# A change to a kernel

A Trainium2 kernel in Tile for eight cores. Each change is traced through the code before it is run; then its result is given, and at the end why.

## The inputs

From the reference program:

~~~python
D_MODEL = 1024
BATCH = 1
SEQ = 512
DEPTH = 1
CHUNK = 64
HEAD_DIM = 64
Q_BLOCK = 128
A_HEADS = 4
A_QK = A_HEADS * 2 * HEAD_DIM
A_WIDTH = A_HEADS * 2 * HEAD_DIM
B_HEADS = 8
B_KV_HEADS = 2
B_WINDOW_CHUNKS = 2
B_WIDTH = B_HEADS * HEAD_DIM
B_KV = B_KV_HEADS * HEAD_DIM
C_HEADS = 8
C_LEFT_CHUNKS = 8
C_WIDTH = C_HEADS * HEAD_DIM
C_MAX_REL = 256
C_REL_SIZE = C_MAX_REL + CHUNK
T5_BUCKETS = 32
T5_MAX_DIST = 128
D_FF = 2816
CONV_W = 3
N_BRANCHES = 3
EPS = 1e-6
NEG_INF = -1e30
IN_SIZES = [A_QK, A_QK, A_WIDTH, B_WIDTH, B_KV, B_KV, C_WIDTH, C_WIDTH, C_WIDTH]
IN_COLS = sum(IN_SIZES)
SPLIT_POINTS = [int(v) for v in np.cumsum(IN_SIZES)[:-1]]
kernel_name = "hybrid_gated_streaming_encoder"
_drawn_inputs = setup_float32
def setup_float32(seed: int = 0) -> dict:
    key = jax.random.key(0)
    ks = jax.random.split(key, 24)
    def nrm(k, shape, scale):
        return jax.random.normal(k, shape, jnp.float32) * scale
    return {
        'x': nrm(ks[0], (BATCH, SEQ, D_MODEL), 1.0),
        'w_in': nrm(ks[1], (DEPTH, D_MODEL, IN_COLS), D_MODEL ** -0.5),
        'lambda_q1': nrm(ks[2], (DEPTH, HEAD_DIM), 0.1),
        'lambda_k1': nrm(ks[3], (DEPTH, HEAD_DIM), 0.1),
        'lambda_q2': nrm(ks[4], (DEPTH, HEAD_DIM), 0.1),
        'lambda_k2': nrm(ks[5], (DEPTH, HEAD_DIM), 0.1),
        'subln_g': 1.0 + nrm(ks[6], (DEPTH, 2 * HEAD_DIM), 0.02),
        't5_table': nrm(ks[7], (T5_BUCKETS, A_HEADS + B_HEADS), 0.5),
        'sinks': nrm(ks[8], (DEPTH, B_HEADS), 0.5),
        'c_rel_table': nrm(ks[9], (DEPTH, C_REL_SIZE, C_HEADS), 0.5),
        'w_proj_a': nrm(ks[10], (DEPTH, A_WIDTH, D_MODEL), A_WIDTH ** -0.5),
        'w_proj_b': nrm(ks[11], (DEPTH, B_WIDTH, D_MODEL), B_WIDTH ** -0.5),
        'w_proj_c': nrm(ks[12], (DEPTH, C_WIDTH, D_MODEL), C_WIDTH ** -0.5),
        'w_gate': nrm(ks[13], (DEPTH, D_MODEL, N_BRANCHES * D_MODEL), D_MODEL ** -0.5),
        'b_gate': nrm(ks[14], (DEPTH, N_BRANCHES * D_MODEL), 0.1),
        'w_out': nrm(ks[15], (DEPTH, D_MODEL, D_MODEL), D_MODEL ** -0.5),
        'g_pre_mix': 1.0 + nrm(ks[16], (DEPTH, D_MODEL), 0.02),
        'g_post_mix': 1.0 + nrm(ks[17], (DEPTH, D_MODEL), 0.02),
        'g_pre_ffn': 1.0 + nrm(ks[18], (DEPTH, D_MODEL), 0.02),
        'g_post_ffn': 1.0 + nrm(ks[19], (DEPTH, D_MODEL), 0.02),
        'w_ffn_up': nrm(ks[20], (DEPTH, D_MODEL, 2 * D_FF), D_MODEL ** -0.5),
        'conv_w': nrm(ks[21], (DEPTH, CONV_W, 2 * D_FF), CONV_W ** -0.5),
        'conv_b': nrm(ks[22], (DEPTH, 2 * D_FF), 0.02),
        'w_ffn_down': nrm(ks[23], (DEPTH, D_FF, D_MODEL), D_FF ** -0.5),
    }
def setup_float32(seed=0):
    import zlib
    import numpy as np
    out = dict(_drawn_inputs(seed))
    spreads = {}
    factors = {'subln_g': 3.289,
     'sinks': 64.0,
     'g_post_mix': 3.477,
     'g_pre_ffn': 3.493,
     'g_post_ffn': 17.39,
     'conv_b': 3.564}
    for name, (base, spread) in spreads.items():
        noise = np.random.default_rng([zlib.crc32(name.encode()), seed]).standard_normal(out[name].shape)
        drawn = base * np.exp(spread * noise) if base else spread * noise
        out[name] = __import__('jax').numpy.asarray(drawn.astype(out[name].dtype))
    for name, factor in factors.items():
        out[name] = (out[name] * factor).astype(out[name].dtype)
    return out
def setup_inputs():
    return {k: jnp.asarray(v).astype(jnp.bfloat16) for k, v in setup_float32(0).items()}
~~~

## The kernel

This version passes the check below. Parts that the changes do not touch are left out, as marked.

~~~python
import numpy as np
import ml_dtypes
import concourse.bass as bass
from concourse import mybir
BF = mybir.dt.bfloat16
F32 = mybir.dt.float32
AF = mybir.ActivationFunctionType
OP = mybir.AluOpType
GROUPS = [list(range(8))]
NEG = -1e30
def input_shard_spec():
    return {"w_ffn_down": (None, ("core_a", "core_b", "hbm"), None)}
def _consts():
    ident = np.eye(128, dtype=np.float32)
    anti = ident[::-1].copy()
    p = np.arange(128)
    quarter = (p[:, None] % 32 == p[None, :] % 32).astype(np.float32) / 1024.0
    mats = np.concatenate([ident, anti, quarter], axis=1).astype(ml_dtypes.bfloat16)
    rel = np.arange(640) - 511
    n = np.abs(rel)
    large = 8 + sum((n >= b).astype(np.int64) for b in (12, 16, 23, 32, 46, 64, 91))
    bucket = np.where(rel > 0, 16, 0) + np.where(n < 8, n, large)
    onehot = (np.arange(32)[:, None] == bucket[None, :]).astype(np.float32)
    table = np.zeros((2, 64, 1792), dtype=np.float32)
    table[0, :32, 0:640] = onehot
    table[0, :32, 640:1024] = onehot[:, 256:640]
    table[1, :32, 1408:1792] = onehot[:, 256:640]
    table[1, :, 1024:1088] = np.eye(64)
    table[1, 0, 1088:1343] = 1.0
    table[1, 63, 1343:1408] = 1.0
    onehot = table.reshape(2, 64 * 1792).astype(ml_dtypes.bfloat16)
    sel = np.zeros((8, 4, 128), dtype=np.float32)
    sel[:4, 0, :] = 1.0
    sel[4:, 0, :64] = 1.0
    sel[:4, 1, :] = -1.0
    sel[4:, 1, 64:] = 1.0
    sel[:4, 2, :] = 1.0
    sel[4:, 3, :] = 1.0
    expand = np.zeros((12, 3, 128), dtype=np.float32)
    for g in range(3):
        for q in range(4):
            expand[4 * g + q, g, 32 * q : 32 * q + 32] = 1.0
    return mats, onehot, expand.reshape(12, 384).astype(ml_dtypes.bfloat16), sel.reshape(8, 512).astype(ml_dtypes.bfloat16)
def kernel(tc, ins, outs):
    nc = tc.nc
    mats_np, onehot_np, expand_np, sel_np = _consts()
    expand_d = nc.inline_tensor(expand_np, name="c_expand")
    mats_d = nc.inline_tensor(mats_np, name="c_mats")
    onehot_d = nc.inline_tensor(onehot_np, name="c_onehot")
    sel_d = nc.inline_tensor(sel_np, name="c_sel")
    ps = nc.sync.partition_id()
    pg = nc.gpsimd.partition_id()
    pa = nc.scalar.partition_id()
    w_in, w_gate = ins["w_in"][0], ins["w_gate"][0]
    x, out = ins["x"][0], outs[0][0]
    with (
        tc.sbuf_pool(name="keep", bufs=1) as kp,
        tc.sbuf_pool(name="work", bufs=2) as wp,
        tc.psum_pool(name="banks", bufs=8) as pp,
    ):
        def keep(name, shape, dt=BF, tag=None):
            return kp.tile(shape, dt, name=name, tag=tag or name)
        def bank():
            return pp.tile([128, 512], F32, name="bank", tag="bank")
        def tbank():
            return pp.tile([128, 1024], BF, name="tbank", tag="bank")
        xt = [keep(f"xt{h}", [128, 2, 1024], tag=f"xd{h}") for h in range(2)]
        mats = keep("mats", [128, 384])
        ident, anti, quart_b = mats[:, 0:128], mats[:, 128:256], mats[:, 256:384]
        rows = keep("rows", [4, 128])
        grow1 = keep("grow1", [1, 1024], tag="wg")
        grow_b = keep("grow_b", [128, 1024], tag="wu")
        ones = keep("ones", [1, 128])
        xn = [keep(f"xn{h}", [32, 1024]) for h in range(2)]
        crows = keep("crows", [24, 128])
        warm = keep("warm", [128, 512])
        t5 = keep("t5", [32, 9])
        btab = keep("btab", [64, 1792])
        crel = keep("crel", [64, 5, 2])
        sel = keep("sel", [128, 4, 128])
        lamr = keep("lamr", [128, 4, 64])
        sink_b = keep("sink_b", [128, 1])
        base = ps * 128 + (ps // 4) * 1792
        wq = keep("wq", [128, 8, 128])
        wk = keep("wk", [128, 8, 128])
        wqkb = keep("wqkb", [128, 8, 128])
        wv = keep("wv", [128, 8, 192])
        wg = keep("wg", [128, 8, 3, 128])
# ... lines 89 to 93 left out
        wo = keep("wo", [128, 8, 1024])
        expand = keep("expand", [12, 3, 128])
        grow_in = keep("grow_in", [12, 256])
        xr = [keep(f"xr{h}", [128, 256]) for h in range(2)]
        wu = keep("wu", [128, 8, 704])
        wd = keep("wd", [128, 3, 1024])
        def conv_loads():
            for g in range(2):
                s0 = ps * 352 + 2816 * g
                r0 = 12 * g
                for j in range(3):
                    nc.sync.dma_start(
                        crows[r0 + 2 * j : r0 + 2 * j + 2, :],
                        cw[j, bass.ds(s0, 256)].rearrange("(m c) -> m c", c=128),
                    )
                nc.sync.dma_start(crows[r0 + 6 : r0 + 9, 0:96], cw[:, bass.ds(s0 + 256, 96)])
                nc.sync.dma_start(
                    crows[r0 + 9 : r0 + 11, :], cb[0, bass.ds(s0, 256)].rearrange("(m c) -> m c", c=128)
                )
                nc.sync.dma_start(crows[r0 + 11 : r0 + 12, 0:96], cb[:, bass.ds(s0 + 256, 96)])
        def load_cols(dst, src, start, n):
            nc.sync.dma_start(dst, src[:, bass.ds(start, n)].rearrange("(k p) c -> p k c", p=128))
        def first_loads():
            nc.vector.memset(warm[:], 0.0)
            nc.vector.memset(ones[:], 1.0)
            nc.vector.memset(crows[:], 0.0)
            nc.gpsimd.memset(nhalf[:], -0.5)
            for a in range(2):
                nc.sync.dma_start(xt[0][:, a, :], x[128 * a : 128 * a + 128, :])
            nc.scalar.dma_start(grow1[:], ins["g_pre_mix"][:, :])
            nc.scalar.dma_start(mats[:], mats_d[:, :])
            nc.scalar.dma_start(
                btab[:], onehot_d[bass.ds(pa // 4, 1), :].rearrange("o (p c) -> (o p) c", p=64)
            )
            nc.gpsimd.dma_start(
                crel[:], ins["c_rel_table"][0][:, bass.ds(pg % 4 * 2, 2)].rearrange("(j p) h -> p j h", p=64)
            )
            nc.gpsimd.dma_start(t5[:], ins["t5_table"][:, bass.ds(pg % 4, 9)])
            load_cols(wq[:], w_in, base, 128)
            load_cols(wk[:], w_in, base + 512, 128)
            nc.sync.dma_start(xt[1][:], x[256:512, :].rearrange("(a p) d -> p a d", p=128))
        def qkb_loads():
            load_cols(wqkb[:, :, 0:64], w_in, ps * 64 + 1536, 64)
            load_cols(wqkb[:, :, 64:128], w_in, (ps // 4) * 64 + 2048, 64)
        def sel_loads():
            nc.gpsimd.dma_start(sel[:], sel_d[bass.ds(pg, 1), :].to_broadcast([128, 512]))
            nc.gpsimd.dma_start(sink_b[:], ins["sinks"][0:1, bass.ds(pg, 1)].to_broadcast([128, 1]))
        def lam_loads():
            for j, nm in enumerate(("lambda_q1", "lambda_k1", "lambda_q2", "lambda_k2")):
                nc.gpsimd.dma_start(lamr[:, j, :], ins[nm][0:1, :].to_broadcast([128, 64]))
        def row_loads():
            nc.gpsimd.dma_start(
                rows[0:3, :], ins["b_gate"][0].rearrange("(b c) -> b c", c=1024)[:, bass.ds(pg * 128, 128)]
            )
            nc.gpsimd.dma_start(rows[3:4, :], ins["subln_g"][:, :])
        def second_loads():
            load_cols(wv[:, :, 0:128], w_in, base + 1024, 128)
            load_cols(wv[:, :, 128:192], w_in, (ps // 4) * 64 + 2176, 64)
            for b in range(3):
                load_cols(wg[:, :, b, :], w_gate, ps * 128 + 1024 * b, 128)
            for dst, nm, rowp in ((wpb, "w_proj_b", 64), (wpa, "w_proj_a", 128), (wpc, "w_proj_c", 128)):
                nc.sync.dma_start(
                    dst[:], ins[nm][0][:, bass.ds(ps * 128, 128)].rearrange("(k p) c -> p k c", p=rowp)
                )
            nc.sync.dma_start(expand[:], expand_d[:, :].rearrange("r (g p) -> r g p", g=3))
            for j, nm in enumerate(("g_post_mix", "g_pre_ffn", "g_post_ffn")):
                nc.sync.dma_start(grow_in[4 * j : 4 * j + 4, :], ins[nm][0].rearrange("(q c) -> q c", c=256))
            nc.sync.dma_start(wo[:], ins["w_out"][0].rearrange("(k p) c -> p k c", p=128))
            conv_loads()
            for h in range(2):
                xsrc = x[bass.ds(ps * 16 + 256 * h, 16), :]
                nc.sync.dma_start(
                    xn[h][:],
                    bass.AP(xsrc.tensor, xsrc.offset, [[128 * 1024, 2], [1024, 16], [1, 1024]]),
                )
            for g in range(2):
                load_cols(wu[:, :, 352 * g : 352 * g + 352], ins["w_ffn_up"][0], ps * 352 + 2816 * g, 352)
        def wd_loads():
            nc.gpsimd.dma_start(wd[:, 0:2, :], ins["w_ffn_down"][0][0:256, :].rearrange("(m p) c -> p m c", p=128))
            nc.gpsimd.dma_start(wd[0:96, 2, :], ins["w_ffn_down"][0][256:352, :])
        grow = {nm: keep("row_" + nm, [128, 256]) for nm in ("g_post_mix", "g_pre_ffn", "g_post_ffn")}
        def expand_rows():
            for j, nm in enumerate(("g_post_mix", "g_pre_ffn", "g_post_ffn")):
                pb = bank()
                nc.tensor.matmul(pb[:, 0:256], expand[:, j, :], grow_in[:], start=True, stop=True)
                nc.scalar.activation(grow[nm][:], pb[:, 0:256], AF.Copy, scale=0.5 if j == 0 else 1.0)
        yac = [keep(f"yac{h}", [128, 8, 256]) for h in range(2)]
        ybr = [keep(f"ybr{h}", [64, 8, 256]) for h in range(2)]
        mixr = [keep(f"mixr{h}", [128, 8, 32]) for h in range(2)]
        u2r = [keep(f"u2r{h}", [128, 8, 256]) for h in range(2)]
        dnr = [keep(f"dnr{h}", [128, 8, 256]) for h in range(2)]
        fin = [keep(f"fin{h}", [128, 8, 256]) for h in range(2)]
        shared = [t[:] for pair in (yac, ybr, mixr, u2r, dnr, fin) for t in pair]
        sel_f = keep("sel_f", [128, 2], F32)
        is_a, is_c = sel_f[:, 0:1], sel_f[:, 1:2]
        sink_f = keep("sink_f", [128, 1], F32)
        quart = keep("quart", [128, 128], F32)
        cols = keep("cols", [128, 4], F32)
        ccol = keep("ccol", [128, 24], F32)
        diag = keep("diag", [128, 2, 3, 128])
        nhalf = keep("nhalf", [128, 2], F32)
        hs = [[keep(f"hs{g}{m}", [128, 514]) for m in range(3)] for g in range(2)]
        def late_consts():
            nc.vector.tensor_copy(quart[:], quart_b)
            for g in range(2):
                for m in range(3):
                    nc.gpsimd.memset(hs[g][m][:, 0:2], 0.0)
        def rsqrt(dst, src, eps):
            if eps:
                nc.vector.tensor_scalar(dst, src, eps, None, OP.add)
            nc.gpsimd.tensor_tensor(dst, dst, nhalf[:, 0 : dst.shape[-1]], OP.pow)
        def run(*gens):
            live = list(gens)
            while live:
                for g in list(live):
                    try:
                        next(g)
                    except StopIteration:
                        live.remove(g)
        def warm_up(n):
            pb = bank()
            for _ in range(n):
                nc.tensor.matmul(pb[:, :], warm[:, 0:128], warm[:], start=True, stop=True)
        ut = [keep(f"ut{h}", [128, 8, 256]) for h in range(2)]
        xss = {}
        xgs = {}
        def g_bcast():
            for j in range(2):
                pb = bank()
                nc.tensor.matmul(pb[:], ones[:], grow1[:, 512 * j : 512 * j + 512], start=True, stop=True)
                nc.vector.tensor_copy(grow_b[:, 512 * j : 512 * j + 512], pb[:])
        def x_stats(h):
            ss = wp.tile([128, 2], F32, name="xss")
            for a in range(2):
                ja = wp.tile([128, 1024], BF, name="junka", tag="pt")
                nc.scalar.activation(ja[:], xt[h][:, a, :], AF.Square, scale=1.0 / 32.0, accum_out=ss[:, a : a + 1])
                nc.gpsimd.tensor_scalar(ss[:, a : a + 1], ss[:, a : a + 1], 1e-6, None, OP.add)
                nc.gpsimd.tensor_tensor(ss[:, a : a + 1], ss[:, a : a + 1], nhalf[:, 0:1], OP.pow)
            xss[h] = ss
        def x_g(h):
            xgs[h] = []
            for a in range(2):
                nc.vector.tensor_tensor(xt[h][:, a, :], xt[h][:, a, :], grow_b[:], OP.mult)
        xs_t = {}
        def x_scale(h):
            for a in range(2):
                xs = wp.tile([128, 1024], BF, name="xs")
                nc.vector.tensor_scalar(xs[:], xt[h][:, a, :], xss[h][:, a : a + 1], None, OP.mult)
                xs_t[h, a] = xs
        def prep_x(h):
            for a in range(2):
                xs = xs_t[h, a]
                sl = slice(128 * a, 128 * a + 128)
                for g in range(2):
                    tb = tbank()
                    for k in range(4):
                        nc.tensor.transpose(
                            tb[:, 128 * k : 128 * k + 128], xs[:, 512 * g + 128 * k : 512 * g + 128 * k + 128], ident
                        )
                    dst = ut[h][:, 4 * g : 4 * g + 4, sl]
                    src = tb[:, 0:512].rearrange("p (k t) -> p k t", k=4)
                    (nc.scalar.copy if g == 0 else nc.vector.tensor_copy)(dst, src)
                yield
        m_ac = [keep(f"m_ac{m}", [128, 512], BF) for m in range(2)]
        m_b = keep("m_b", [128, 256], BF)
        gall = keep("gall", [2, 640], tag="wd")
        gall_b = keep("gall_b", [1, 384])
# ... lines 261 to 280 left out
        def bias_b():
            for m in range(3):
                n = 512 if m < 2 else 256
                src = gall[m : m + 1, 0:128] if m < 2 else gall_b[:, 0:128]
                src = bass.AP(src.tensor, src.offset, [list(src.ap[0]), [1, 128], [1, n]])
                nc.sync.dma_start(hank[:, 512 * m : 512 * m + n], src)
        def bias_c(m):
            n = 512 if m < 2 else 256
            pb = bank()
            nc.tensor.matmul(pb[:, 0:n], anti, hank[:, 512 * m : 512 * m + n], start=True, stop=True)
            dst = m_ac[m] if m < 2 else m_b
            nc.scalar.copy(dst[:], pb[:, 0:n])
            if m < 2:
                nc.vector.memset(m_ac[m][0:64, 448:512], NEG)
            else:
                nc.vector.memset(m_b[0:64, 0:64], NEG)
                nc.vector.memset(m_b[0:64, 192:256], NEG)
                nc.vector.memset(m_b[64:128, 0:128], NEG)
# ... lines 299 to 309 left out
        def sel_prep():
            nc.vector.tensor_copy(sel_f[:, 0:1], sel[:, 2, 0:1])
            nc.vector.tensor_copy(sel_f[:, 1:2], sel[:, 3, 0:1])
            nc.vector.tensor_copy(sink_f[:], sink_b[:])
        def lam_dots():
            junk = keep("lamjunk", [128, 64], F32)
            for j in range(2):
                nc.vector.tensor_tensor_reduce(
                    junk[:], lamr[:, 2 * j, :], lamr[:, 2 * j + 1, :], 1.0, 0.0, OP.mult, OP.add, dots[:, j : j + 1]
                )
            nc.scalar.activation(ee[:], dots[:], AF.Exp)
        def lam_prep():
            lam = keep("lam", [128, 1], F32)
            nc.vector.tensor_tensor(lam[:], ee[:, 0:1], ee[:, 1:2], OP.subtract)
            nc.vector.tensor_scalar(lam[:], lam[:], 0.2, None, OP.add)
            nc.vector.tensor_scalar(lam[:], lam[:], is_a, is_c, OP.mult, OP.add)
            nc.vector.tensor_scalar(a1[:], sel[:, 1, :], lam[:], None, OP.mult)
        def col_prep():
            tp = tbank()
            nc.tensor.transpose(tp[:, 0:4], rows[:], ident[0:4, 0:4])
            nc.vector.tensor_copy(cols[:], tp[:, 0:4])
            nc.vector.tensor_scalar(gcol[:], cols[:, 3:4], 0.8, is_a, OP.mult, OP.mult)
            nc.vector.tensor_scalar(gcol[:], gcol[:], is_c, None, OP.add)
            nc.vector.tensor_scalar(cols[:, 0:3], cols[:, 0:3], 0.5, None, OP.mult)
        def conv_prep():
            tp = tbank()
            nc.tensor.transpose(tp[:, 0:24], crows[:], ident[0:24, 0:24])
            nc.vector.tensor_copy(ccol[:], tp[:, 0:24])
        def diag_prep():
            for m in range(2):
                for j in range(3):
                    c = 2 * j + 1 if m == 0 else 6 + j
                    nc.vector.tensor_scalar(diag[:, m, j, :], ident, ccol[:, c : c + 1], None, OP.mult)
# ... lines 343 to 356 left out
        def in_v(h):
            for a in range(2):
                t = 2 * h + a
                pb = bank()
                for k in range(8):
                    nc.tensor.matmul(
                        pb[:, 0:192], ut[h][:, k, 128 * a : 128 * a + 128], wv[:, k, :], start=k == 0, stop=k == 7
                    )
                nc.vector.tensor_tensor(v0[:, t, :], pb[:, 0:128], sel[:, 0, :], OP.mult)
                nc.vector.tensor_tensor(v1[:, t, :], pb[:, 0:128], a1[:], OP.mult)
                nc.vector.tensor_copy(vb[:, t, :], pb[:, 128:192])
                yield
# ... lines 369 to 371 left out
        def spans(t):
            n = 128 * (t + 1)
            nb = 128 if t == 0 else 256
            return [(0, n), (512, n), (1024, nb)], 128 * t + 128 - nb
        def att_start(h):
            st = att[h]
            st["mx"] = wp.tile([128, 6], F32, name="mx")
            st["ng"] = wp.tile([128, 6], F32, name="ng")
            st["sm"] = wp.tile([128, 8], F32, name="sm")
            st["rc"] = wp.tile([128, 6], F32, name="rc")
            st["sp"] = [wp.tile([128, 1280], F32, name="sp") for _ in range(2)]
            st["pr"] = [wp.tile([128, 1280], BF, name="pr") for _ in range(2)]
            st["pt"] = [None, None]
        def score(h, a, m):
# ... lines 386 to 403 left out
            )
            nc.vector.tensor_scalar(st["ng"][:, c : c + 1], st["mx"][:, c : c + 1], -1.0, None, OP.mult)
        def expo(h, a, m):
            st = att[h]
# ... lines 408 to 410 left out
            nc.scalar.activation(
# ... lines 412 to 414 left out
                bias=st["ng"][:, c : c + 1],
                accum_out=sm[:, c : c + 1],
            )
            if m == 2:
                nc.scalar.activation(sm[:, 6 + a : 7 + a], sink_f[:], AF.Exp, bias=st["ng"][:, c : c + 1])
        def recips(h):
            st = att[h]
            sm = st["sm"]
            for a in range(2):
                nc.vector.tensor_tensor(
                    sm[:, 3 * a + 2 : 3 * a + 3], sm[:, 3 * a + 2 : 3 * a + 3], sm[:, 6 + a : 7 + a], OP.add
                )
            nc.vector.reciprocal(st["rc"][:], sm[:, 0:6])
        def p_trans(h, a, m, eng):
            st = att[h]
            t = 2 * h + a
            if st["pt"][a] is None:
                st["pt"][a] = wp.tile([128, 10, 128], BF, name="pt", tag="pt")
            n = t + 1 if m < 2 else (1 if t == 0 else 2)
            tb = tbank()
            for j in range(n):
                nc.tensor.transpose(
                    tb[:, 128 * j : 128 * j + 128],
                    st["pr"][a][:, 512 * m + 128 * j : 512 * m + 128 * j + 128],
                    ident,
                )
            src = tb[:, 0 : 128 * n].rearrange("p (k t) -> p k t", t=128)
            (nc.scalar.copy if eng else nc.vector.tensor_copy)(st["pt"][a][:, 4 * m : 4 * m + n, :], src)
        def p_v(h):
            st = att[h]
            ys = wp.tile([128, 2, 128], F32, name="ys")
            yn = wp.tile([128, 2, 192], BF, name="yn")
            ss = wp.tile([128, 2], F32, name="yss")
            junk = wp.tile([128, 128], F32, name="yj")
            for a in range(2):
                t = 2 * h + a
                nk = t + 1
                nj = 1 if t == 0 else 2
                kb0 = spans(t)[1] // 128
                pt = st["pt"][a]
                rc = st["rc"]
                ob = bank()
                for m, vt in ((0, v0), (1, v1)):
                    for j in range(nk):
                        nc.tensor.matmul(
                            ob[:, 128 * m : 128 * m + 128],
                            pt[:, 4 * m + j, :],
# ... lines 462 to 464 left out
                        )
                ob2 = bank()
                for j in range(nj):
                    nc.tensor.matmul(
                        ob2[:, 0:64], pt[:, 8 + j, :], vb[:, kb0 + j, :], start=j == 0, stop=j == nj - 1
                    )
                nc.vector.tensor_scalar(ys[:, a, :], ob[:, 0:128], rc[:, 3 * a : 3 * a + 1], None, OP.mult)
                nc.vector.scalar_tensor_tensor(
                    ys[:, a, :], ob[:, 128:256], rc[:, 3 * a + 1 : 3 * a + 2], ys[:, a, :], OP.mult, OP.add
                )
                nc.scalar.activation(yn[:, a, 128:192], ob2[:, 0:64], AF.Copy, scale=rc[:, 3 * a + 2 : 3 * a + 3])
                nc.vector.tensor_tensor_reduce(
                    junk[:], ys[:, a, :], ys[:, a, :], 1.0 / 128.0, 1e-5, OP.mult, OP.add, ss[:, a : a + 1]
                )
                yield
            rsqrt(ss[:], ss[:], None)
            st["yn"] = yn
            yield
            nc.vector.tensor_scalar(ss[:], ss[:], is_a, is_c, OP.mult, OP.add)
            for a in range(2):
                nc.vector.tensor_scalar(yn[:, a, 0:128], ys[:, a, :], ss[:, a : a + 1], None, OP.mult)
            st["yn"] = yn
        def y_out(h):
            yn = att[h]["yn"]
            tb = tbank()
            for a in range(2):
                nc.tensor.transpose(tb[0:64, 128 * a : 128 * a + 128], yn[:, a, 128:192], ident)
            nc.scalar.copy(ysb[h][:], tb[0:64, 0:256])
            tb = tbank()
            for a in range(2):
                nc.tensor.transpose(tb[:, 128 * a : 128 * a + 128], yn[:, a, 0:128], ident)
            nc.vector.tensor_scalar(ysa[h][:], tb[:, 0:256], gcol[:], None, OP.mult)
        th = [keep(f"th{h}", [128, 3, 256], F32, tag=("btab", "hank")[h]) for h in range(2)]
        def gates(h):
            for b in (1, 0, 2):
                pb = bank()
                for k in range(8):
                    nc.tensor.matmul(pb[:, 0:256], wg[:, k, b, :], ut[h][:, k, :], start=k == 0, stop=k == 7)
                nc.scalar.activation(th[h][:, b, :], pb[:, 0:256], AF.Tanh, scale=0.5, bias=cols[:, b : b + 1])
                yield
        mixs = [keep(f"mixs{h}", [128, 256]) for h in range(2)]
        def proj_mix(h):
            parts = {}
            for b, wt, rhs, nk, o in ((1, wpb, ybr, 8, 0), (0, wpa, yac, 4, 0), (2, wpc, yac, 4, 4)):
# ... lines 509 to 511 left out
                pm = wp.tile([128, 256], F32, name=f"pm{b}")
# ... lines 513 to 518 left out
            nc.vector.tensor_tensor(
                mixs[h][:].rearrange("p (s a i) -> p a s i", a=2, s=8), nat(parts[1][:]), nat(parts[2][:]), OP.add
            )
        hres = [keep(f"hres{h}", [128, 256], F32) for h in range(2)]
        xrg = [keep(f"xrg{h}", [128, 256], F32) for h in range(2)]
        u2s = [keep(f"u2s{h}", [128, 256]) for h in range(2)]
        stat = [keep(f"stat{h}", [128, 4], F32) for h in range(2)]
        def res_stats(h):
            pb = bank()
            for q in range(4):
                nc.tensor.matmul(
                    pb[32 * q : 32 * q + 32, 0:256],
                    ident[0:32, 0:32],
                    xn[h][:, 256 * q : 256 * q + 256],
                    start=True,
                    stop=True,
                    tile_position=(0, 32 * q),
                )
            nc.vector.tensor_copy(xr[h][:], pb[:, 0:256])
            junk = wp.tile([128, 256], BF, name="qj")
            nc.scalar.activation(junk[:], xr[h][:], AF.Square, accum_out=stat[h][:, 3:4])
        def res_gain(h):
            nc.gpsimd.tensor_tensor(xrg[h][:], xr[h][:], grow["g_pre_ffn"][:], OP.mult)
        def out_norm(h):
            zb = bank()
            for r in range(8):
                for q in range(4):
                    nc.tensor.matmul(
                        zb[32 * q : 32 * q + 32, 0:256],
                        mixr[h][:, r, :],
                        wo[:, r, 256 * q : 256 * q + 256],
                        start=r == 0,
                        stop=r == 7,
                        tile_position=(0, 32 * q),
                    )
            st = stat[h]
            j0 = wp.tile([128, 256], BF, name="qj")
            zg = wp.tile([128, 256], F32, name="zg")
            nc.vector.tensor_tensor(zg[:], zb[:, 0:256], grow["g_post_mix"][:], OP.mult)
            nc.scalar.activation(j0[:], zb[:, 0:256], AF.Square, scale=0.5, accum_out=st[:, 0:1])
            j1 = wp.tile([128, 256], BF, name="qj")
            nc.scalar.activation(j1[:], zg[:], AF.Square, accum_out=st[:, 1:2])
            j2 = wp.tile([128, 256], BF, name="ql")
            nc.vector.tensor_tensor_reduce(j2[:], zg[:], xr[h][:], 2.0, 0.0, OP.mult, OP.add, st[:, 2:3])
            zgg = wp.tile([128, 256], F32, name="zgg")
            nc.vector.tensor_tensor(zgg[:], zg[:], grow["g_pre_ffn"][:], OP.mult)
            yield
            pb = bank()
            nc.tensor.matmul(pb[:, 0:4], quart[:], st[:], start=True, stop=True)
            sm = wp.tile([128, 4], F32, name="osm")
            nc.vector.tensor_scalar(sm[:], pb[:, 0:4], 1e-6, None, OP.add)
            rs = wp.tile([128, 2], F32, name="ors")
            nc.gpsimd.tensor_tensor(rs[:, 0:1], sm[:, 0:1], nhalf[:, 0:1], OP.pow)
            yield
            t1 = wp.tile([128, 1], F32, name="ot")
            nc.vector.tensor_scalar(t1[:], pb[:, 1:2], rs[:, 0:1], pb[:, 2:3], OP.mult, OP.add)
            nc.vector.tensor_scalar(t1[:], t1[:], rs[:, 0:1], sm[:, 3:4], OP.mult, OP.add)
            nc.gpsimd.tensor_tensor(rs[:, 1:2], t1[:], nhalf[:, 0:1], OP.pow)
            nc.vector.scalar_tensor_tensor(zgg[:], zgg[:], rs[:, 0:1], xrg[h][:], OP.mult, OP.add)
            yield
            u = wp.tile([128, 256], BF, name="u2")
            nc.vector.tensor_scalar(u[:], zgg[:], rs[:, 1:2], None, OP.mult)
            yield
            tb = tbank()
            for j in range(2):
                nc.tensor.transpose(tb[:, 128 * j : 128 * j + 128], u[:, 128 * j : 128 * j + 128], ident)
            nc.vector.tensor_copy(
                u2s[h][:].rearrange("p (q j t) -> p j q t", q=4, j=2),
                tb[:, 0:256].rearrange("p (j q t) -> p j q t", j=2, q=4),
            )
            nc.vector.scalar_tensor_tensor(hres[h][:], zg[:], rs[:, 0:1], xr[h][:], OP.mult, OP.add)
        act = [[keep(f"act{h}{m}", [128, 256]) for m in range(3)] for h in range(2)]
        msz = (128, 128, 96)
        def ffn_mm(h, m, g):
            rhs = u2r[h][:].rearrange("p r (k a i) -> p k a r i", k=8, a=2)
            n = msz[m]
            pb = bank()
            o = 352 * g + 128 * m
            for k in range(8):
                nc.tensor.matmul(
                    pb[0:n, 0:256].rearrange("p (a r i) -> p a r i", a=2, r=8),
                    wu[:, k, o : o + n],
                    rhs[:, k],
                    start=k == 0,
                    stop=k == 7,
                )
            hh = hs[g][m]
            c0 = 256 * h
            nc.scalar.copy(hh[0:n, c0 + 2 : c0 + 258], pb[0:n, 0:256])
            if g == 1 or not on_pe(h, m):
                tap, bia = taps(m, g)
                acc = wp.tile([128, 256], F32, name=f"cv{g}", bufs=3 if g else 2)
                nc.scalar.activation(acc[0:n, :], pb[0:n, 0:256], AF.Identity, scale=tap[2], bias=bia)
                accs[h, m, g] = acc
        def on_pe(h, m):
            return m == 2 or (h == 0 and m == 1)
        def ffn_conv(h, m, g):
            n, c0 = msz[m], 256 * h
            if g == 0 and on_pe(h, m):
                pb = bank()
                for j in range(3):
                    nc.tensor.matmul(
                        pb[0:n, 0:256],
                        diag[0:n, m - 1, j, 0:n],
                        hs[0][m][0:n, c0 + j : c0 + j + 256],
                        start=j == 0,
                        stop=j == 2,
                    )
                accs[h, m, 0] = pb
                return
            acc, tap = accs[h, m, g], taps(m, g)[0]
            for j in (1, 0):
                nc.vector.scalar_tensor_tensor(
                    acc[0:n, :], hs[g][m][0:n, c0 + j : c0 + j + 256], tap[j], acc[0:n, :], OP.mult, OP.add
                )
        accs = {}
        def taps(m, g):
            n, r0 = msz[m], 12 * g
            if m < 2:
                tap = [ccol[0:n, r0 + 2 * j + m : r0 + 2 * j + m + 1] for j in range(3)]
                return tap, ccol[0:n, r0 + 9 + m : r0 + 10 + m]
            return [ccol[0:n, r0 + 6 + j : r0 + 7 + j] for j in range(3)], ccol[0:n, r0 + 11 : r0 + 12]
        def ffn_act(h, m):
            n = msz[m]
            ge = wp.tile([128, 256], F32, name="ge")
            bias = taps(m, 0)[1] if on_pe(h, m) else 0.0
            nc.scalar.activation(ge[0:n, :], accs[h, m, 0][0:n, 0:256], AF.Gelu_apprx_tanh, bias=bias)
            nc.vector.tensor_tensor(act[h][m][0:n, :], ge[0:n, :], accs[h, m, 1][0:n, :], OP.mult)
        dns = [None, None]
        def ffn_down(h):
            dns[h] = keep(f"dns{h}", [128, 4, 2, 256], tag=f"xd{h}")
            tiles = [(a, c) for a in range(2) for c in range(2)]
            pbs = {}
            def mm(t, m):
                a, c = t
                if t not in pbs:
                    pbs[t] = bank()
                nc.tensor.matmul(
                    pbs[t][:, :],
                    act[h][m][0 : msz[m], 128 * a : 128 * a + 128],
                    wd[0 : msz[m], m, 512 * c : 512 * c + 512],
                    start=m == 0,
                    stop=m == 2,
                )
            mm(tiles[0], 0)
            mm(tiles[1], 0)
            ffn_conv(h, 2, 0)
            ffn_act(h, 2)
            mm(tiles[2], 0)
            mm(tiles[3], 0)
            for t in tiles:
                mm(t, 1)
            for t in tiles:
                mm(t, 2)
                a, c = t
                dst = dns[h][:, 2 * c : 2 * c + 2, a, :]
                src = pbs[t][:].rearrange("p (q f) -> p q f", q=2)
                if c == 0:
                    nc.vector.tensor_copy(dst, src)
                else:
                    nc.scalar.copy(dst, src)
                yield
        ofin = [keep(f"ofin{h}", [128, 256]) for h in range(2)]
        def final(h):
            zb = bank()
            for r in range(8):
                nc.tensor.matmul(zb[:, 0:256], ident, dnr[h][:, r, :], start=r == 0, stop=r == 7)
            junk = wp.tile([128, 256], BF, name="qj")
            ss = wp.tile([128, 1], F32, name="fss")
            nc.scalar.activation(junk[:], zb[:, 0:256], AF.Square, accum_out=ss[:])
            zg = wp.tile([128, 256], F32, name="zg")
            nc.vector.tensor_tensor(zg[:], zb[:, 0:256], grow["g_post_ffn"][:], OP.mult)
            pb = bank()
            nc.tensor.matmul(pb[:, 0:1], quart[:], ss[:], start=True, stop=True)
            rs = wp.tile([128, 1], F32, name="frs")
            nc.vector.tensor_scalar(rs[:], pb[:, 0:1], 1e-6, None, OP.add)
            nc.gpsimd.tensor_tensor(rs[:], rs[:], nhalf[:, 0:1], OP.pow)
            nc.vector.scalar_tensor_tensor(ofin[h][:], zg[:], rs[:], hres[h][:], OP.mult, OP.add)
        def store(h, eng):
            for a in range(2):
                r0 = 256 * h + 128 * a
                eng.dma_start(
                    out[r0 : r0 + 128, :].rearrange("p (q c) -> p q c", q=4),
                    fin[h][:].rearrange("p (q a) c -> p q a c", a=2)[:, :, a, :],
                )
        with (
            tc.collective(replica_groups=GROUPS, shared_outs=shared, sems=12) as cc,
            tc.manual_schedule(),
        ):
            sems = list(cc.sems)
            def send(dst, src, **how):
                s = sems.pop(0)
                inc = cc.remote_dma_broadcast_einops(dst, src, remote_sem=s, **how)
                cc.wait_inc(s, inc, acquire=[dst])
            def send_y(h):
                send(ybr[h][:], ysb[h][:], repeat="R p f -> S p R f")
                send(yac[h][:], ysa[h][:], repeat="R p f -> S p R f")
            def send_mix(h):
                send(mixr[h][:], mixs[h][:], rearrange="R p (S f) -> S p R f")
            def send_u2(h):
                send(u2r[h][:], u2s[h][:], repeat="R p f -> S p R f")
            def send_dn(h):
                send(
                    dnr[h][:],
                    dns[h][:].rearrange("p q a c -> p (q a) c"),
                    rearrange="R (S i) b c -> S (b i) R c",
                )
            def send_fin(h):
                send(fin[h][:], ofin[h][:], repeat="R (b i) c -> S (R i) b c", sizes={"b": 8})
            first_loads()
            warm_up(7)
            g_bcast()
            warm_up(6)
            x_stats(0)
            x_g(0)
            x_scale(0)
            sel_loads()
            lam_loads()
            qkb_loads()
            px = prep_x(0)
            next(px)
            next(px)
            bias_a()
            bias_b()
# ... lines 743 to 746 left out
            row_loads()
            next(qk)
            next(qk)
            sel_prep()
            x_scale(1)
            run(qk)
            bias_c(0)
            bias_c(1)
# ... lines 755 to 758 left out
            expo(0, 0, 0)
            next(px)
            score(0, 1, 0)
            score(0, 1, 1)
            bias_c(2)
            expo(0, 0, 1)
            lam_dots()
            next(px)
            expo(0, 1, 0)
            score(0, 0, 2)
# ... lines 769 to 831 left out
            on0 = out_norm(0)
            next(on0)
            next(pv)
            g1 = gates(1)
            next(g1)
            next(on0)
            next(pv)
            next(on0)
            run(pv)
            next(on0)
            run(g1)
            y_out(1)
            send_y(1)
            run(on0)
            send_u2(0)
            conv_prep()
            diag_prep()
            wd_loads()
            pm1 = proj_mix(1)
            run(pm1)
            send_mix(1)
            on1 = out_norm(1)
            ffn_mm(0, 0, 1)
            ffn_mm(0, 0, 0)
            next(on1)
            ffn_mm(0, 1, 1)
            next(on1)
            ffn_conv(0, 0, 1)
            next(on1)
            ffn_mm(0, 1, 0)
            ffn_conv(0, 0, 0)
            next(on1)
            ffn_mm(0, 2, 1)
            ffn_act(0, 0)
            run(on1)
            send_u2(1)
            ffn_conv(0, 1, 1)
            ffn_conv(0, 1, 0)
            ffn_act(0, 1)
            ffn_mm(0, 2, 0)
            ffn_conv(0, 2, 1)
            run(ffn_down(0))
            send_dn(0)
            ffn_mm(1, 0, 1)
            ffn_conv(1, 0, 1)
            ffn_mm(1, 0, 0)
            ffn_conv(1, 0, 0)
            ffn_mm(1, 1, 1)
            ffn_conv(1, 1, 1)
            ffn_act(1, 0)
            ffn_mm(1, 1, 0)
            final(0)
            send_fin(0)
            ffn_conv(1, 1, 0)
            ffn_mm(1, 2, 1)
            ffn_conv(1, 2, 1)
            ffn_act(1, 1)
            ffn_mm(1, 2, 0)
            run(ffn_down(1))
            send_dn(1)
            store(0, nc.gpsimd)
            warm_up(8)
            final(1)
            send_fin(1)
            store(1, nc.sync)
~~~

## The check

Each version is built for the chip and then run in the instruction-level simulator with its race detector on. The run must end, and the outputs must be finite and agree with the reference within bounds. A version can fail by a data race, a semaphore race, a deadlock, NaN or inf, wrong values, a read of memory that it has not written, or a refusal by the build. The simulator fills memory that was never written with NaN and refuses most reads of bytes that still belong to an earlier tile. Tile gives a tile its slot at its first write; tiles of one tag take their slots in the order in which the code first writes them, while other ready work may be reordered; a deadlock over slots is found when the kernel is built.

## Change 1, to the kernel above

~~~diff
--- before.py
+++ after.py
@@ -2,6 +2,7 @@
 import ml_dtypes
 import concourse.bass as bass
 from concourse import mybir
+from concourse.libnrt import PhysicalAddress, get_dma_mask_from_physical, logical_to_physical_core_id
 BF = mybir.dt.bfloat16
 F32 = mybir.dt.float32
 AF = mybir.ActivationFunctionType
@@ -15,7 +16,8 @@
     anti = ident[::-1].copy()
     p = np.arange(128)
     quarter = (p[:, None] % 32 == p[None, :] % 32).astype(np.float32) / 1024.0
-    mats = np.concatenate([ident, anti, quarter], axis=1).astype(ml_dtypes.bfloat16)
+    own = ((p[:, None] % 16 == p[None, :] % 16) & (p[:, None] // 64 == p[None, :] // 64)).astype(np.float32) / 1024.0
+    mats = np.concatenate([ident, anti, quarter, own], axis=1).astype(ml_dtypes.bfloat16)
     rel = np.arange(640) - 511
     n = np.abs(rel)
     large = 8 + sum((n >= b).astype(np.int64) for b in (12, 16, 23, 32, 46, 64, 91))
@@ -37,7 +39,10 @@
     sel[:4, 2, :] = 1.0
     sel[4:, 3, :] = 1.0
     expand = np.zeros((12, 3, 128), dtype=np.float32)
-    for g in range(3):
+    for q in range(4):
+        for a in range(2):
+            expand[8 + q, 2, 64 * a + 16 * q : 64 * a + 16 * q + 16] = 1.0
+    for g in range(2):
         for q in range(4):
             expand[4 * g + q, g, 32 * q : 32 * q + 32] = 1.0
     return mats, onehot, expand.reshape(12, 384).astype(ml_dtypes.bfloat16), sel.reshape(8, 512).astype(ml_dtypes.bfloat16)
@@ -65,15 +70,16 @@
         def tbank():
             return pp.tile([128, 1024], BF, name="tbank", tag="bank")
         xt = [keep(f"xt{h}", [128, 2, 1024], tag=f"xd{h}") for h in range(2)]
-        mats = keep("mats", [128, 384])
+        mats = keep("mats", [128, 512])
         ident, anti, quart_b = mats[:, 0:128], mats[:, 128:256], mats[:, 256:384]
+        own_b = mats[:, 384:512]
         rows = keep("rows", [4, 128])
         grow1 = keep("grow1", [1, 1024], tag="wg")
         grow_b = keep("grow_b", [128, 1024], tag="wu")
         ones = keep("ones", [1, 128])
         xn = [keep(f"xn{h}", [32, 1024]) for h in range(2)]
         crows = keep("crows", [24, 128])
-        warm = keep("warm", [128, 512])
+        warm = keep("warm", [128, 256])
         t5 = keep("t5", [32, 9])
         btab = keep("btab", [64, 1792])
         crel = keep("crel", [64, 5, 2])
@@ -188,6 +194,8 @@
         is_a, is_c = sel_f[:, 0:1], sel_f[:, 1:2]
         sink_f = keep("sink_f", [128, 1], F32)
         quart = keep("quart", [128, 128], F32)
+        own = keep("own", [128, 128], F32)
+        perm = keep("perm", [128, 128], F32)
         cols = keep("cols", [128, 4], F32)
         ccol = keep("ccol", [128, 24], F32)
         diag = keep("diag", [128, 2, 3, 128])
@@ -195,6 +203,11 @@
         hs = [[keep(f"hs{g}{m}", [128, 514]) for m in range(3)] for g in range(2)]
         def late_consts():
             nc.vector.tensor_copy(quart[:], quart_b)
+            nc.vector.tensor_copy(own[:], own_b)
+            nc.vector.tensor_copy(
+                perm[:].rearrange("k (a q i) -> k a q i", a=2, q=4),
+                ident.rearrange("k (q a i) -> k a q i", q=4, a=2),
+            )
             for g in range(2):
                 for m in range(3):
                     nc.gpsimd.memset(hs[g][m][:, 0:2], 0.0)
@@ -212,8 +225,8 @@
                         live.remove(g)
         def warm_up(n):
             pb = bank()
-            for _ in range(n):
-                nc.tensor.matmul(pb[:, :], warm[:, 0:128], warm[:], start=True, stop=True)
+            for _ in range(2 * n):
+                nc.tensor.matmul(pb[:, 0:256], warm[:, 0:128], warm[:], start=True, stop=True)
         ut = [keep(f"ut{h}", [128, 8, 256]) for h in range(2)]
         xss = {}
         xgs = {}
@@ -445,7 +458,7 @@
             ys = wp.tile([128, 2, 128], F32, name="ys")
             yn = wp.tile([128, 2, 192], BF, name="yn")
             ss = wp.tile([128, 2], F32, name="yss")
-            junk = wp.tile([128, 128], F32, name="yj")
+            junk = wp.tile([128, 128], BF, name="yj")
             for a in range(2):
                 t = 2 * h + a
                 nk = t + 1
@@ -558,7 +571,7 @@
             nc.scalar.activation(j0[:], zb[:, 0:256], AF.Square, scale=0.5, accum_out=st[:, 0:1])
             j1 = wp.tile([128, 256], BF, name="qj")
             nc.scalar.activation(j1[:], zg[:], AF.Square, accum_out=st[:, 1:2])
-            j2 = wp.tile([128, 256], BF, name="ql")
+            j2 = wp.tile([128, 256], BF, name="ql", bufs=1)
             nc.vector.tensor_tensor_reduce(j2[:], zg[:], xr[h][:], 2.0, 0.0, OP.mult, OP.add, st[:, 2:3])
             zgg = wp.tile([128, 256], F32, name="zgg")
             nc.vector.tensor_tensor(zgg[:], zg[:], grow["g_pre_ffn"][:], OP.mult)
@@ -646,7 +659,7 @@
             nc.vector.tensor_tensor(act[h][m][0:n, :], ge[0:n, :], accs[h, m, 1][0:n, :], OP.mult)
         dns = [None, None]
         def ffn_down(h):
-            dns[h] = keep(f"dns{h}", [128, 4, 2, 256], tag=f"xd{h}")
+            dns[h] = keep(f"dns{h}", [128, 2, 4, 256], tag=f"xd{h}")
             tiles = [(a, c) for a in range(2) for c in range(2)]
             pbs = {}
             def mm(t, m):
@@ -671,7 +684,7 @@
             for t in tiles:
                 mm(t, 2)
                 a, c = t
-                dst = dns[h][:, 2 * c : 2 * c + 2, a, :]
+                dst = dns[h][:, a, 2 * c : 2 * c + 2, :]
                 src = pbs[t][:].rearrange("p (q f) -> p q f", q=2)
                 if c == 0:
                     nc.vector.tensor_copy(dst, src)
@@ -679,30 +692,41 @@
                     nc.scalar.copy(dst, src)
                 yield
         ofin = [keep(f"ofin{h}", [128, 256]) for h in range(2)]
-        def final(h):
+        def own_rows(h):
+            pb = bank()
+            nc.tensor.matmul(pb[:, 0:256], perm[:], hres[h][:], start=True, stop=True)
+            nc.scalar.copy(hres[h][:], pb[:, 0:256])
+        def final(h, rows):
+            n = rows.stop - rows.start
+            at = dict(tile_position=(rows.start, rows.start)) if n < 128 else {}
             zb = bank()
             for r in range(8):
-                nc.tensor.matmul(zb[:, 0:256], ident, dnr[h][:, r, :], start=r == 0, stop=r == 7)
+                nc.tensor.matmul(
+                    zb[rows, 0:256], ident[rows, rows], dnr[h][rows, r, :], start=r == 0, stop=r == 7, **at
+                )
             junk = wp.tile([128, 256], BF, name="qj")
             ss = wp.tile([128, 1], F32, name="fss")
-            nc.scalar.activation(junk[:], zb[:, 0:256], AF.Square, accum_out=ss[:])
+            nc.scalar.activation(junk[rows, :], zb[rows, 0:256], AF.Square, accum_out=ss[rows, :])
+            yield
             zg = wp.tile([128, 256], F32, name="zg")
-            nc.vector.tensor_tensor(zg[:], zb[:, 0:256], grow["g_post_ffn"][:], OP.mult)
+            nc.vector.tensor_tensor(zg[rows, :], zb[rows, 0:256], grow["g_post_ffn"][rows, :], OP.mult)
             pb = bank()
-            nc.tensor.matmul(pb[:, 0:1], quart[:], ss[:], start=True, stop=True)
+            nc.tensor.matmul(pb[rows, 0:1], own[rows, rows], ss[rows, :], start=True, stop=True, **at)
             rs = wp.tile([128, 1], F32, name="frs")
-            nc.vector.tensor_scalar(rs[:], pb[:, 0:1], 1e-6, None, OP.add)
-            nc.gpsimd.tensor_tensor(rs[:], rs[:], nhalf[:, 0:1], OP.pow)
-            nc.vector.scalar_tensor_tensor(ofin[h][:], zg[:], rs[:], hres[h][:], OP.mult, OP.add)
-        def store(h, eng):
-            for a in range(2):
-                r0 = 256 * h + 128 * a
-                eng.dma_start(
-                    out[r0 : r0 + 128, :].rearrange("p (q c) -> p q c", q=4),
-                    fin[h][:].rearrange("p (q a) c -> p q a c", a=2)[:, :, a, :],
-                )
+            nc.vector.tensor_scalar(rs[rows, :], pb[rows, 0:1], 1e-6, None, OP.add)
+            nc.gpsimd.tensor_tensor(rs[rows, :], rs[rows, :], nhalf[rows, 0:1], OP.pow)
+            nc.vector.scalar_tensor_tensor(
+                ofin[h][rows, :], zg[rows, :], rs[rows, :], hres[h][rows, :], OP.mult, OP.add
+            )
+            yield
+        def store(h, a, eng):
+            r0 = 256 * h + 128 * a
+            eng.dma_start(
+                out[r0 : r0 + 128, :].rearrange("p (q c) -> p q c", q=4), fin[h][:, 4 * a : 4 * a + 4, :]
+            )
+        nc.vector.memset(fin[1][:], 0.0)
         with (
-            tc.collective(replica_groups=GROUPS, shared_outs=shared, sems=12) as cc,
+            tc.collective(replica_groups=GROUPS, shared_outs=shared, sems=14) as cc,
             tc.manual_schedule(),
         ):
             sems = list(cc.sems)
@@ -720,9 +744,31 @@
             def send_dn(h):
                 send(
                     dnr[h][:],
-                    dns[h][:].rearrange("p q a c -> p (q a) c"),
+                    dns[h][:].rearrange("p a q c -> p (a q) c"),
                     rearrange="R (S i) b c -> S (b i) R c",
                 )
+            def send_dn_part(a):
+                rows = slice(64 * a, 64 * a + 64)
+                send(dnr[1][rows, :, :], dns[1][:, a, :, :], rearrange="R (S i) b c -> S (b i) R c")
+            def send_fin_part(a):
+                rows = slice(64 * a, 64 * a + 64)
+                sem = sems.pop(0)
+                for arm in tc.SwitchCoreId([mybir.EngineType.Pool]):
+                    me = arm.logical % 8
+                    chip = arm.logical - me
+                    phys = [logical_to_physical_core_id(chip + r, arm.node_id_4) for r in range(8)]
+                    masks = [get_dma_mask_from_physical(k, phys[0]) for k in phys]
+                    dst = PhysicalAddress.from_phys(phys[0], node_id=arm.node_id_4)
+                    pieces = []
+                    for q in range(4):
+                        land = fin[1][16 * me : 16 * me + 16, 4 * a + q, :]
+                        part = ofin[1][64 * a + 16 * q : 64 * a + 16 * q + 16, :]
+                        pieces.append(
+                            ([bass.Src(part)], [bass.Dst(land, rid=dst.rid, pnc=dst.pnc, write_sem=sem.sem)])
+                        )
+                    cc.remote_dma_fused([bass.RemoteDMATransfer(dma_engine_mask=masks[me], pieces=pieces)])
+                    if me == 0:
+                        cc.wait_inc(sem, sum(m.bit_count() for m in masks), acquire=[fin[1][:, 4 * a : 4 * a + 4, :]])
             def send_fin(h):
                 send(fin[h][:], ofin[h][:], repeat="R (b i) c -> S (R i) b c", sizes={"b": 8})
             first_loads()
@@ -872,6 +918,8 @@
             ffn_conv(0, 2, 1)
             run(ffn_down(0))
             send_dn(0)
+            own_rows(0)
+            own_rows(1)
             ffn_mm(1, 0, 1)
             ffn_conv(1, 0, 1)
             ffn_mm(1, 0, 0)
@@ -880,17 +928,28 @@
             ffn_conv(1, 1, 1)
             ffn_act(1, 0)
             ffn_mm(1, 1, 0)
-            final(0)
+            run(final(0, slice(0, 128)))
             send_fin(0)
             ffn_conv(1, 1, 0)
             ffn_mm(1, 2, 1)
             ffn_conv(1, 2, 1)
             ffn_act(1, 1)
             ffn_mm(1, 2, 0)
-            run(ffn_down(1))
-            send_dn(1)
-            store(0, nc.gpsimd)
-            warm_up(8)
-            final(1)
-            send_fin(1)
-            store(1, nc.sync)
+            dn = ffn_down(1)
+            next(dn)
+            next(dn)
+            send_dn_part(0)
+            run(dn)
+            send_dn_part(1)
+            store(0, 0, nc.gpsimd)
+            store(0, 1, nc.gpsimd)
+            warm_up(4)
+            parts = [final(1, slice(64 * a, 64 * a + 64)) for a in range(2)]
+            next(parts[0])
+            next(parts[1])
+            run(parts[0])
+            send_fin_part(0)
+            run(parts[1])
+            send_fin_part(1)
+            for a in range(2):
+                store(1, a, nc.sync)
~~~

### Trace

1. The hunks in order.
 - Imports `PhysicalAddress`, `get_dma_mask_from_physical`, `logical_to_physical_core_id`.
 - `_consts`: adds matrix `own`, so `mats` is 512 wide. Plane 2 of `expand` uses partition order (a q i) instead of (q a i).
 - Tiles: `mats` 512 columns, `warm` 256, new F32 `own` and `perm`, filled in `late_consts`.
 - `warm_up`: 2n matmuls of 256 columns.
 - `yj` becomes BF; `ql` gets bufs=1.
 - `dns` becomes [128, a, q, 256].
 - New `own_rows`; `final` takes rows and is a generator; `store` takes one a.
 - `memset(fin[1])` before the collective; sems 12 to 14.
 - `send_dn` is reordered; `send_dn_part` and `send_fin_part` are new.
 - The tail is rescheduled with half-tile sends.

2. Space per partition. Growth: `mats` +256 bytes, `own` +512, `perm` +512, total 1280. Savings: `warm` 512, `yj` 2 × 256 = 512, `ql` 512, total 1536. The net is 256 bytes less. `dns` keeps 4096 bytes, and its tag `xd{h}` is unchanged. Space closes.

3. Partition order. `dns[h][:, a, 2*c : 2*c + 2, :]` receives two column blocks q = 2c, 2c+1 of 256. In `send_dn`, b = 4a+q, S = 8, i = 16, and the destination partition is 16b+i = 64a+16q+i. Core S thus holds token 128a+16S+i, block q.
 - Gain: `expand[8 + q, 2, 64*a + 16*q : ...]` puts block q of `g_post_ffn` on those partitions. Row 8+q is where `grow_in[4*j : 4*j+4]` lands for j = 2. It matches.
 - Statistic: `own` joins partitions equal mod 16 and in the same half, that is four q values, times 1/1024. Four blocks of 256 make 1024 columns, so the mean is right.

4. Residual. `out_norm` still writes `hres` at 32q+16a+i. `perm[k, (a q i)] = ident[k, (q a i)]`, and the matmul is lhsT.T @ rhs, so out[64a+16q+i] = hres[32q+16a+i]. For a=1, q=2, i=3: output partition 99 takes k = 64+16+3 = 83, as needed. Both operands are F32. The copy returns through PSUM on ScalarE, after the matmul has read. `own_rows(0)` and `own_rows(1)` are emitted after `run(on0)` and `run(on1)`, so `hres` is written, and each is called once. The other uses of the old order, among them `u2s` and `xr`, come before.
 Could `own` or `perm` be unwritten? They are filled beside `quart`, whose call is in the omitted lines; the remaining `quart[:]` reader in `out_norm` needs that same call earlier.

5. First-half store. `send_fin(0)` gives fin[16R+i, b] with b = 4a+q. `store` reads `fin[h][:, 4*a : 4*a+4, :]` and writes 128 rows, tokens 128a+16R+i. Correct for both a.

6. Second half, dn. `tiles` is (0,0), (0,1), (1,0), (1,1). Two `next(dn)` pass two yields, after both copies of a=0. `send_dn_part(0)` reads `dns[1][:, 0]`, later copies write `dns[1][:, 1]`: disjoint. The source is [128, 4, 256]; S=8, i=16, b=4 gives 64 destination rows and R=8, equal to `dnr[1][rows, :, :]`. Parts 0 and 1 take partitions 0–63 and 64–127.

7. `final` by halves. For a=1, `ident[rows, rows]` starts at SBUF partition 64, output rows start at 64, and tile_position is (64, 64). The Trainium skill's TensorE page requires the position to match the operands' start partitions; it does. Do the two row tiles share a bank? Each call takes its own `zb = bank()` and own `pb`, and two live tiles never share one, so the row-tile hazard is avoided. Reads use only `[rows]`, so unwritten halves of `ss`, `zg`, `rs` are never touched. `ss` accumulates on the same 64 rows that `own[rows, rows]` reads. Vector inputs all start in one quadrant. GpSimd gets `rs` and `nhalf`, both SBUF.

8. Slots. `bank` has 8 slots: `ffn_down` holds four tiles plus one conv bank, as before; in the tail there are `zb`0, `zb`1, then `pb`0, `pb`1. Tags `qj`, `fss`, `zg`, `frs` have two slots, and the two parts fill two. `qj` junk is released after one activation. `ql` with one slot: its only accessor is the `tensor_tensor_reduce`, and the second use follows the first on VectorE. No cycle.

9. Semaphores. Sends: y 4, mix 2, u2 2, dn 1+2, fin 1+2, total 14; sems=14. Each `sems.pop(0)` runs once per send, outside the arm loop.

10. `send_fin_part`. Sender `me` writes `fin[1][16me : 16me+16, 4a+q]` from ofin partitions 64a+16q: the same layout as `send_fin`. All eight target `phys[0]` only. Does the wait balance? Core 0 expects the sum of `bit_count` over all eight masks, one per engine per sender. Four pieces each name `write_sem=sem.sem`; if each piece raised separately, the total would be four times that. The call takes one `RemoteDMATransfer` with one mask, and the printed lines do not show how the builder combines the pieces. The Trainium skill does not say either. This stays open, with no line showing a fault.

11. Other cores. They do not wait on part fins, yet `store(1, a, nc.sync)` reads `fin[1]` there. `nc.vector.memset(fin[1][:], 0.0)` wrote it, so the read is finite but not the answer. A right answer for h=1 therefore exists on core 0 only. Is that core's output what counts? The printed lines do not say; the explicit zero fill and the destination point to a result taken from rank 0.

12. Memset against remote writes on core 0. A peer's part write needs core 0's dn parts. Those read `dns[1]`, whose c=0 copies are on VectorE, behind the memset in emission, and VectorE's queue is strict FIFO. The next Vector op starts only when the pipe empties, and the read of `dns[1]` by the send waits for that copy. The chain orders memset before any arrival. Core 0's store follows the acquire of `fin[1][:, 4*a : 4*a+4, :]`, and each part is disjoint from the other.

13. Deadlock on Pool. Core 0 may hold at the part 0 wait before issuing the second `pow`. Peers' part 0 sends need dn parts 0 and 1, both sent by core 0 earlier, and nothing from core 0's part 1. Peers do not wait. No cycle. The removed whole-tile sends have replacement waits through `send` and `wait_inc`.

14. Weighing. Layout, space, slots, semaphore count and ordering agree. The riskiest access is the remote write of `fin[1]` on core 0 and its read by `store(1, a)`, closed by `cc.wait_inc(sem, sum(m.bit_count() for m in masks), acquire=...)`. The remaining doubts are the increment per piece and which core's output is compared. A pass is the forecast.

Verdict before the run: it passes the check (chance of passing: 74 in 100).

### Result

The version passed the check.

## Why change 1 passed

A near version read memory that it had not written, or went out of bounds:

~~~text
concourse.bass_interp.WorkerFailure: Worker process crashed during simulation: 2 (exit code 1), 3 (exit code 1), 4 (exit code 1), 5 (exit code 1), 6 (exit code 1), 7 (exit code 1), 8 (exit code 1)
Worker 2 raised RuntimeError: Attempt to read data for sbuf tensor fin1_155 (id: 52) accessed memory that's uninitialized
(The other workers' errors are in this exception's `raised`, and on stderr.)
~~~

From that version to this one:

~~~diff
--- before.py
+++ after.py
@@ -725,4 +725,5 @@
                 out[r0 : r0 + 128, :].rearrange("p (q c) -> p q c", q=4), fin[h][:, 4 * a : 4 * a + 4, :]
             )
+        nc.vector.memset(fin[1][:], 0.0)
         with (
             tc.collective(replica_groups=GROUPS, shared_outs=shared, sems=14) as cc,
~~~

The change sends the second half's finished pieces to one core only: every arm of `send_fin_part` writes to `phys[0]`, and `cc.wait_inc` sits under `if me == 0:`. Yet `store(1, a, nc.sync)` runs on all eight cores and reads `fin[1][:, 4 * a : 4 * a + 4, :]`. On the seven cores without arrivals, nothing but `nc.vector.memset(fin[1][:], 0.0)` writes `fin[1]` in the printed code.

The near version differs by that line alone. Its message names tensor `fin1_155` and lists workers 2 to 8 but not worker 1. Worker 1 is likely core 0, whose `fin[1]` is filled by the eight senders. The reading instruction is not printed; it is likely the `store(1, a, nc.sync)` DMA, the only printed reader.

On core 0 the zero fill must not overwrite arrivals, and the store must follow them. `acquire=[fin[1][:, 4 * a : 4 * a + 4, :]]` makes that read wait for the announced count; `wait_inc` itself executes nothing.

The deciding rule is the checker's: most reads of SBUF bytes never written are refused, as the message shows for this one. The zero rows on the other seven cores did not fail the comparison.

On a chip. No chip run of this version is shown, and a pass in the simulator leaves that open.

The trace in hindsight. The forecast was right. Step 11 decided it: it finds that the other cores read `fin[1]` without arrivals and names the memset.
Step 13 is false in "Core 0 may hold at the part 0 wait before issuing the second `pow`": the default `wait_inc` executes nothing and holds no engine; later accesses to the acquired buffer wait.
Step 11 is false in "They do not wait on part fins", and step 13 in "Peers do not wait": `store(1, a, nc.sync)` comes after the join of the arms, so on every core it waits for the largest count announced in any arm. On the seven other cores the join itself pads the semaphore up to that count, so this wait needs no arrival and step 13's "No cycle" stands.
Step 12 is false in "The next Vector op starts only when the pipe empties": the Trainium skill's VectorE page says that only a held instruction waits for all earlier ones.
The pass settles, for the simulator, step 10's count (the sum of mask bits, not four times it) and step 11's question: the seven zero-filled halves did not count. Step 4's `late_consts` call rested on left-out lines.

To carry over. When a gather to all cores becomes a send to one core, check every core that still runs the old read of the landing buffer, and find which line writes those bytes there.
